# A change to a kernel

A Trainium2 kernel in Tile. Each change is traced through the code before it is run; then its result is given, and at the end why.

## The inputs

From the reference program:

~~~python
D_MODEL = 1024
BATCH = 1
SEQ = 256
DEPTH = 2
D_MIX = D_MODEL
D_CONV = D_MIX // 4
D_LRU = D_MIX // 4
D_ATTN = D_MIX // 2
CONV_KERNEL = 31
LRU_HEADS = 4
LRU_HEAD_DIM = D_LRU // LRU_HEADS
LRU_CONV = 4
LRU_C = 8.0
HEAD_DIM = 64
N_Q_HEADS = D_ATTN // HEAD_DIM
N_KV_HEADS = 2
GQA_REP = N_Q_HEADS // N_KV_HEADS
KV_DIM = N_KV_HEADS * HEAD_DIM
WINDOW = 128
BLOCK = 128
REL_BUCKETS = 32
REL_MAX_DIST = 128
D_FF = 2816
ALPHA = (2.0 * DEPTH) ** 0.25
BETA = (8.0 * DEPTH) ** -0.25
LN_EPS = 1e-5
D_IN = 2 * D_CONV + 2 * D_LRU + D_ATTN + 2 * KV_DIM
DEPTH_2 = 1
GRID_W = 64
CTX_LEN = 256
ATT_HEADS = 8
ATT_KV_HEADS = 2
ATT_GROUPS = ATT_HEADS // ATT_KV_HEADS
ATT_DIM = ATT_HEADS * HEAD_DIM
KV_DIM_2 = ATT_KV_HEADS * HEAD_DIM
ROPE_BASE = 10000.0
ATT_SCALE = HEAD_DIM ** -0.5
NEG_INF = -1e30
RWKV_HEADS = 8
RWKV_DIM = RWKV_HEADS * HEAD_DIM
DECAY_LORA = 64
ICL_LORA = 64
GATE_LORA = 128
GN_EPS = 64e-5
N_EXPERTS = 32
TOP_K = 4
D_EXPERT = D_MODEL
SWIGLU_LIMIT = 7.0
def setup_inputs(seed=0):
    out = dict(first_inputs(seed))
    for name, value in second_inputs(seed + 1).items():
        if name != "x":
            out[name + "_2"] = value
    return out
def setup_inputs(seed=0):
    import zlib
    import numpy as np
    out = dict(_drawn_inputs(seed))
    spreads = {}
    factors = {'conv_dw_b': 3.121,
     'conv_ln_b': 4.797,
     'lru_ba': 6.479,
     'lru_bx': 8.0,
     'attn_sinks': 8.0,
     'g_post_ffn_2': 4.015,
     'att_sinks_2': 8.0,
     'w2_f_2': 3.088,
     'ln_x_b_2': 3.653,
     'b_router_2': 2.857,
     'b_gate_up_2': 8.0,
     'b_down_2': 8.0}
    for name, (base, spread) in spreads.items():
        noise = np.random.default_rng([zlib.crc32(name.encode()), seed]).standard_normal(out[name].shape)
        drawn = base * np.exp(spread * noise) if base else spread * noise
        out[name] = jnp.asarray(drawn.astype(out[name].dtype))
    for name, factor in factors.items():
        out[name] = (out[name] * factor).astype(out[name].dtype)
    return out
~~~

## The kernel

This version passes the check below. Parts that the changes do not touch are left out, as marked.

~~~python
import math
from contextlib import ExitStack
import numpy as np
import concourse.bass as bass
import concourse.tile as tile
from concourse import mybir
from concourse._compat import with_exitstack
F32 = mybir.dt.float32
F32R = mybir.dt.float32r
I32 = mybir.dt.int32
AF = mybir.ActivationFunctionType
ALU = mybir.AluOpType
AX = mybir.AxisListType
PSUM = bass.MemoryType.PSUM
P = 128
# ... lines 16 to 18 left out
NB = DFF // 256
ALPHA = (2.0 * DEPTH) ** 0.25
LN_EPS = 1e-5
RMS_EPS = 1e-6
GN_EPS = 64e-5
CK = 31
NEG = -1e30
# ... lines 26 to 32 stand in the diff
C_GPRE, C_N = 103, 111
class Ctx:
    pass
def bc(ap, n, axis):
    s = list(ap.shape)
    idx = [slice(None)] * len(s)
    idx.insert(axis, None)
    s.insert(axis, n)
    return ap[tuple(idx)].to_broadcast(s)
@with_exitstack
def program(ctx: ExitStack, tc: tile.TileContext, a, out, dbg=None, upto=99, only=None):
    nc = tc.nc
    dbg = dbg or {}
    def tpool(**k):
        return tc.tile_pool(reuse_waits="tile", **k)
    V, S, G, T = nc.vector, nc.scalar, nc.gpsimd, nc.tensor
    def dump(name, ap):
# ... lines 50 to 57 stand in the diff
    ident = const("ident", [P, P], src=a["ident"])
    def mm3(o, lh, ll, rh, rl, start, stop):
        T.matmul(o, lh, rh, start=start, stop=False)
        T.matmul(o, lh, rl, start=False, stop=False)
        T.matmul(o, ll, rh, start=False, stop=stop)
    def rstd_of(pool, ssum, scale, eps, tag, n=1):
        v = pool.tile([P, n], F32, name=tag + "v", tag=tag + "v")
        G.tensor_scalar(v, ssum, scale, eps, op0=ALU.mult, op1=ALU.add)
        r = pool.tile([P, n], F32, name=tag + "r", tag=tag + "r")
        G.tensor_tensor(r, v, mhalf[:, :n], op=ALU.pow)
# ... lines 68 to 79 stand in the diff
            self.srcs, self.stg, self.hl, self.ahead = srcs, stg, hl, ahead
            self.n = 0
            self.t = {}
        def ensure(self, i):
            while self.n < min(i + 1, len(self.srcs)):
                src = self.srcs[self.n]
                w = src.shape[-1]
                f = self.stg.tile([P, 2048], F32, name="wst", tag="wst")
                nc.sync.dma_start(f[:, :w], src)
                h = self.hl.tile([P, 2048], F32R, name="wh", tag="wh")
                S.copy(h[:, :w], f[:, :w])
                l = self.hl.tile([P, 2048], F32R, name="wl", tag="wl")
                V.tensor_tensor(l[:, :w], f[:, :w], h[:, :w].bitcast(F32), op=ALU.subtract)
# ... lines 93 to 97 left out
    def second_consts(pool):
# ... lines 99 to 111 left out
        V.tensor_scalar(k.h, cc[:, C_W0:C_W0 + 16], 0.5, None, op0=ALU.mult)
        k.ka = pool.tile([P, 2, 4], F32, name="kah")
        V.tensor_scalar(k.ka[:, 0], cc[:, C_KA:C_KA + 4], 0.5, None, op0=ALU.mult)
        V.tensor_scalar(k.ka[:, 1], k.ka[:, 0], -1.0, 1.0, op0=ALU.mult, op1=ALU.add)
        k.mu0 = pool.tile([P, 15], F32, name="mu0")
        V.tensor_tensor(k.mu0, cc[:, C_MP:C_MP + 15], cc[:, C_MN:C_MN + 15], op=ALU.add)
        V.tensor_scalar(k.mu0, k.mu0, -1.0, 1.0, op0=ALU.mult, op1=ALU.add)
        return k
    def normed_T(pool, pst, xt, mod, dst_h, dst_l):
# ... lines 121 to 129 left out
        for c in range(8):
            ps = pst.tile([P, 512], F32, name="tp", tag="tp")
            for t in range(2):
                T.transpose(ps[:, t * P:(t + 1) * P], xs[t][:, c * P:(c + 1) * P], ident)
            f = pool.tile([P, 256], F32, name="hch", tag="hch", bufs=2)
            V.tensor_scalar(f, ps[:, :256], modc[:, mod, 0, c:c + 1], modc[:, mod, 1, c:c + 1],
                            op0=ALU.mult, op1=ALU.add)
            S.copy(dst_h[:, c], f)
            V.tensor_tensor(dst_l[:, c], f, dst_h[:, c].bitcast(F32), op=ALU.subtract)
# ... lines 139 to 145 left out
    def proj_tok(ps, w, t, hh, hl_, n=256, off=0):
# ... lines 147 to 151 left out
    def shifted(pool, k2, ps, ch, dst):
# ... lines 153 to 155 left out
        S.activation(z[:, 1:257], ps, AF.Identity, bias=cc[:, C_BIN + ch:C_BIN + ch + 1])
        V.tensor_scalar(dst, z[:, 1:257], k2.mu0[:, ch:ch + 1], None, op0=ALU.mult)
        V.scalar_tensor_tensor(dst, z[:, 0:256], cc[:, C_MP + ch:C_MP + ch + 1], dst, op0=ALU.mult, op1=ALU.add)
        V.scalar_tensor_tensor(dst, z[:, 2:258], cc[:, C_MN + ch:C_MN + ch + 1], dst, op0=ALU.mult, op1=ALU.add)
    CH = dict(wl=0, al=1, k=2, v=6, r=10, gl=14)
    def wkv(pool, psb, pst, k2, f, s_in, s_out, yT):
# ... lines 162 to 165 left out
        V.tensor_tensor(kkr, f.kT, bc(cc[:, C_KK:C_KK + 4], 256, 2), op=ALU.mult)
# ... lines 167 to 174 left out
        S.activation(rn, rn, AF.Exp, scale=-0.5)
        kkn = pool.tile([P, 4, 256], F32, name="kkn")
        V.tensor_tensor(kkn, kkr, rn, op=ALU.mult)
        AR, BKT, M, kd = [], [], [], []
        PC = pool.tile([P, 2, 4, 4], F32, name="PC")
        for d in range(2):
# ... lines 181 to 232 left out
            for p in range(4):
                for h in range(2):
                    hs = slice(64 * h, 64 * h + 64)
# ... lines 236 to 317 left out
        for k in range(4):
            cs = (k, 3 - k)
# ... lines 320 to 344 left out
            for d in range(2):
                for p in range(4):
                    for h in range(2):
                        hs = slice(64 * h, 64 * h + 64)
                        T.matmul(ps[hs, d, p], BK[d][:, cs[d], p, hs], UV[d][:, cs[d], P * p + 64 * h:P * p + 64 * h + 64],
                                 start=True, stop=True)
            if k < 3 or s_out is not None:
                sn = s_out if k == 3 else sts[k % 2]
                for h in range(2):
                    hs = slice(64 * h, 64 * h + 64)
                    src = ps[hs]
                    if st is not None:
                        src = pool.tile([P, 2, 4, 64], F32, name="sa", tag="e0")[hs]
# ... lines 358 to 360 left out
            if yT is not None:
                py = psb.tile([P, 2, 4, 64], F32, name="wb", tag="wb")
                for d in range(2):
                    for p in range(4):
                        T.matmul(py[:, d, p], st[:, d, p].rearrange("q h i -> q (h i)"), AR[d][:, 4 * p + cs[d], 1],
                                 start=d == p == 0, stop=False, skip_group_check=True)
                        for h in range(2):
                            hs = slice(64 * h, 64 * h + 64)
# ... lines 369 to 485 left out
    def block1():
        KF, KM = 0.25 / ALPHA, 1.0 / ALPHA
        EPS = LN_EPS / (ALPHA * ALPHA)
        with ExitStack() as p1:
# ... lines 490 to 493 left out
            pgu = p1.enter_context(tpool(name="p1g", bufs=2, space=PSUM))
# ... lines 495 to 564 left out
            def ffn_ht(t):
                st = state[t]
                pt = pst.tile([P, 4, P], F32, name="tp", tag="tp")
# ... lines 568 to 573 left out
            def ffn_down(l, ph, t, b):
                st = state[t]
                if b == 0:
                    st.acc = pac.tile([P, 2, 512], F32, name="acc", tag="acc")
# ... lines 578 to 594 left out
            def mixer_consts(l):
# ... lines 596 to 629 left out
                m.hs = per.tile([P, 2, 256], F32, name="hs", tag="hs")
# ... lines 631 to 652 left out
            def conv_in(l, t):
# ... lines 654 to 658 left out
                pt = pst.tile([P, 4, P], F32, name="tp", tag="tp")
# ... lines 660 to 670 left out
            def conv_out(l, t):
                m, st = mx, state[t]
                pt = pst.tile([P, 4, P], F32, name="tp", tag="tp")
# ... lines 674 to 682 left out
                pt = pst.tile([P, 4, P], F32, name="tp", tag="tp")
# ... lines 684 to 692 left out
            def kv_in(l, t):
# ... lines 694 to 698 left out
                pt = pst.tile([P, 4, P], F32, name="tp", tag="tp")
# ... lines 700 to 702 left out
            def lru(l, t):
# ... lines 704 to 707 left out
                pt = pst.tile([P, 4, P], F32, name="tp", tag="tp")
# ... lines 709 to 752 left out
            def attn(l, t):
# ... lines 754 to 757 left out
                pt = pst.tile([P, 4, P], F32, name="tp", tag="tp")
# ... lines 759 to 762 left out
                W = P * (t + 1)
# ... lines 764 to 780 left out
                po = pst.tile([P, 4, P], F32, name="tp", tag="tp")
# ... lines 782 to 795 left out
                st.yh = per.tile([P, 8, P], F32R, name="yh", tag=f"xh{t}")
                st.yl = per.tile([P, 8, P], F32R, name="yl", tag=f"xl{t}")
                split(st.yh[:, 4:8], st.yl[:, 4:8], po)
                split(st.yh[:, 2:4], st.yl[:, 2:4], st.av[:, 2])
            def wout(l, t, i):
                st = state[t]
                if i == 3:
                    st.acc = pac.tile([P, 2, 512], F32, name="acc", tag="acc")
# ... lines 804 to 842 left out
    def block2(hf):
        with ExitStack() as p2:
# ... lines 845 to 939 left out
            with ExitStack() as pw:
# ... lines 941 to 945 left out
                for t in range(2):
                    po = pst.tile([P, 4, P], F32, name="tp", tag="tp")
                    for c in range(4):
# ... lines 949 to 951 left out
                        ob = P - P * t
# ... lines 953 to 965 left out
                        for g in range(2):
# ... lines 967 to 971 left out
                            (S.copy if g else V.tensor_copy)(pT, pp)
                            for b in range(4):
                                T.matmul(po[64 * g:64 * g + 64, c], vall[:, b, 64 * g:64 * g + 64], pT[:, b],
                                         start=b == 0, stop=b == 3)
                    S.copy(ah[:, :, t * P:(t + 1) * P], po)
                    V.tensor_tensor(al_[:, :, t * P:(t + 1) * P], po, ah[:, :, t * P:(t + 1) * P].bitcast(F32), op=ALU.subtract)
                g2 = ap_.tile([P, 512], F32, name="g2")
                nc.scalar.dma_start(g2, a["g2"])
                S.activation(gl, gl, AF.Tanh, scale=0.5)
                V.tensor_scalar(gl, gl, 1.0, 0.5, op0=ALU.add, op1=ALU.mult)
                ynT = ap_.tile([P, 4, 256], F32, name="ynT")
                for t in range(2):
                    ps = pst.tile([P, 4, P], F32, name="tp", tag="tp")
                    for p in range(4):
                        T.transpose(ps[:, p], yT[:, p, t * P:(t + 1) * P], ident)
# ... lines 987 to 991 left out
                    V.tensor_tensor(yc, pv, bc(st_[:, 0], 64, 2), op=ALU.subtract)
# ... lines 993 to 996 left out
                    V.tensor_tensor(yc, yc, bc(r, 64, 2), op=ALU.mult)
                    ps = pst.tile([P, 4, P], F32, name="tp", tag="tp")
                    ycf = yc.rearrange("q h i -> q (h i)")
                    for p in range(4):
                        T.transpose(ps[:, p], ycf[:, p * P:(p + 1) * P], ident)
                    for p in range(4):
                        V.tensor_scalar(ynT[:, p, t * P:(t + 1) * P], ps[:, p], cc[:, C_LW + p:C_LW + p + 1],
                                        cc[:, C_LB + p:C_LB + p + 1], op0=ALU.mult, op1=ALU.add)
                for p in range(4):
# ... lines 1006 to 1012 left out
                    S.copy(rh[:, p], o)
                    V.tensor_tensor(rl[:, p], o, rh[:, p].bitcast(F32), op=ALU.subtract)
            dump("atT", ah.bitcast(F32))
            dump("rwT", rh.bitcast(F32))
            with ExitStack() as pw:
                mp = pw.enter_context(tpool(name="p2m", bufs=1))
                stg = pw.enter_context(tpool(name="p2n", bufs=1))
                hlp = pw.enter_context(tpool(name="p2o", bufs=2))
# ... lines 1021 to 1023 left out
                for j in range(8):
                    ps = psb.tile([P, 2, 256], F32, name="wb", tag="wb")
                    h, l = stream.get(j // 2)
                    for i, (yh, yl) in enumerate(((ah, al_), (rh, rl))):
                        for k in range(4):
                            o = 256 * (4 * i + k) + P * (j % 2)
                            T.matmul(ps[:, i], h[:, o:o + P], yh[:, k], start=k == 0, stop=False)
                            T.matmul(ps[:, i], h[:, o:o + P], yl[:, k], start=False, stop=False)
                            T.matmul(ps[:, i], l[:, o:o + P], yh[:, k], start=False, stop=k == 3)
# ... lines 1033 to 1036 left out
                    S.copy(mh[:, j], m0[:, 0])
                    V.tensor_tensor(ml[:, j], m0[:, 0], mh[:, j].bitcast(F32), op=ALU.subtract)
                rows = mp.tile([P, 3, D], F32, name="rows")
                make_rows(mp, pst, "tp", [rows[:, i] for i in range(3)], range(3))
                acc = [[psb.tile([P, 512], F32, name="wb", tag="wb") for h in range(2)] for t in range(2)]
                for i in range(4):
                    h, l = stream.get(4 + i)
                    for t in range(2):
                        for c in range(2):
                            k = 2 * i + c
                            for hf_ in range(2):
                                o = 1024 * c + 512 * hf_
                                mm3(acc[t][hf_], mh[:, k, t * P:(t + 1) * P], ml[:, k, t * P:(t + 1) * P],
                                    h[:, o:o + 512], l[:, o:o + 512], k == 0, k == 7)
                for t in range(2):
                    ss = mp.tile([P, 2], F32, name="mss", tag="mss", bufs=2)
                    junk = mp.tile([P, 512], F32, name="junk", tag="junk", bufs=2)
                    for h in range(2):
                        S.activation(junk, acc[t][h], AF.Square, accum_out=ss[:, h:h + 1])
                    V.tensor_tensor(ss[:, 0:1], ss[:, 0:1], ss[:, 1:2], op=ALU.add)
                    r = rstd_of(mp, ss[:, 0:1], 1.0 / D, 4 * RMS_EPS, f"mr{t}")
                    for h in range(2):
                        s_ = slice(512 * h, 512 * h + 512)
                        V.scalar_tensor_tensor(hf[t][:, s_], acc[t][h], r, rows[:, 2, s_], op0=ALU.mult, op1=ALU.mult)
# ... lines 1061 to 1065 left out
                    V.scalar_tensor_tensor(hf[t], xf[t], r, rows[:, 1], op0=ALU.mult, op1=ALU.mult)
                    V.tensor_tensor(hf[t], hf[t], rows[:, 0], op=ALU.add)
                    dump(f"hf{t}", hf[t])
    def experts(hf, pool, wp):
        with ExitStack() as p3:
            px = ExitStack()
            pp = px.enter_context(tpool(name="p3p", bufs=1))
# ... lines 1073 to 1079 stand in the diff
            wr = pp.tile([P, 8, NE], F32, name="wr")
            nc.scalar.dma_start(wr, a["wrouter"])
            br = pp.tile([P, NE], F32, name="br")
            nc.scalar.dma_start(br, a["brouter"].to_broadcast([P, NE]))
            bgu = pp.tile([64, 2, 512], F32, name="bgu")
            nc.scalar.dma_start(bgu, a["bgu"])
            bgh = pool.tile([64, 2, 512], F32R, name="bgh")
            S.copy(bgh, bgu)
            bgl = pool.tile([64, 2, 512], F32R, name="bgl")
            V.tensor_tensor(bgl, bgu, bgh.bitcast(F32), op=ALU.subtract)
# ... lines 1090 to 1093 left out
            for t in range(2):
                hT = pp.tile([P, 8, P], F32, name="hfT", tag="hfT")
                for q in range(2):
                    ps = pms.tile([P, 4, P], F32, name="ms", tag="ms")
                    for c in range(4):
                        T.transpose(ps[:, c], hf[t][:, (4 * q + c) * P:(4 * q + c + 1) * P], ident)
                    (V.tensor_copy if q else S.copy)(hT[:, 4 * q:4 * q + 4], ps)
                ps = pms.tile([P, 512], F32, name="ms", tag="ms")
                for k in range(8):
                    T.matmul(ps[:, :NE], hT[:, k], wr[:, k], start=k == 0, stop=k == 7)
                lg = pp.tile([P, NE], F32, name="lg", tag="lg", bufs=2)
                V.tensor_tensor(lg, ps[:, :NE], br, op=ALU.add)
                mx = pp.tile([P, 8], F32, name="mx8", tag="mx8", bufs=2)
                V.max(mx, lg)
                s_ = pp.tile([P, NE], F32, name=f"sel{t}")
                ab = pp.tile([P, 1], F32, name="nab", tag="nab", bufs=2)
                eq = pp.tile([P, 2, NE], F32, name="eqs", tag="eqs", bufs=2)
# ... lines 1111 to 1113 left out
                V.tensor_scalar(eq[:, 0], lg, mx[:, 3:4], None, op0=ALU.is_equal)
                V.tensor_tensor_scan(eq[:, 1], ones[:, :NE], eq[:, 0], 0.0, op0=ALU.mult, op1=ALU.add)
# ... lines 1116 to 1124 left out
                V.memset(gt, 0.0)
                V.tensor_scalar(gt[:, :NE], lg, sm, None, op0=ALU.mult)
                gates.append(gt)
                sel.append(s_)
            pos, gh = [], []
            for t in range(2):
                ps = pms.tile([P, 512], F32, name="ms", tag="ms")
# ... lines 1132 to 1141 stand in the diff
                gh.append(h_)
            ps = pms.tile([P, 512], F32, name="ms", tag="ms")
            for t in range(2):
                T.matmul(ps[:, :NE], tri[:, 1], sel[t], start=t == 0, stop=t == 1)
            cnt = pool.tile([P, NE], I32, name="cnt")
            V.tensor_copy(cnt, ps[:, :NE])
            acc = [[pac.tile([P, 512], F32, name=f"ac{t}{h}") for h in range(2)] for t in range(2)]
            for t in range(2):
                ps = pms.tile([P, 512], F32, name="ms", tag="ms")
                T.transpose(ps[:, :P], gates[t], ident)
                gT = pp.tile([P, P], F32, name="gTt", tag="gTt")
                V.tensor_copy(gT, ps[:, :P])
                for h in range(2):
                    T.matmul(acc[t][h], gT, bdn[:, 512 * h:512 * h + 512], start=True, stop=False, skip_group_check=True)
# ... lines 1156 to 1164 stand in the diff
                return ob
            def gather(xg, oh):
                n = xg.shape[2]
                for q in range(2):
                    ps = pms.tile([P, 4, n], F32, name="ms", tag="ms")
                    for c in range(4):
                        for t in range(2):
                            cc_ = (4 * q + c) * P
                            T.matmul(ps[:, c], hf[t][:, cc_:cc_ + P], oh[t], start=t == 0, stop=t == 1)
                    S.copy(xg[:, 4 * q:4 * q + 4], ps)
            def up(pl, xg, ob, W, r, bufs):
                ps = pgu.tile([P, 512], F32, name="eg", tag="eg")
                T.matmul(ps, ob.rearrange("p a s -> p (a s)"), bgh[:, r], start=True, stop=False, skip_group_check=True)
                T.matmul(ps, ob.rearrange("p a s -> p (a s)"), bgl[:, r], start=False, stop=False, skip_group_check=True)
                for k in range(8):
                    for j in range(2):
# ... lines 1181 to 1186 stand in the diff
                S.activation(th, gg, AF.Tanh, scale=0.5 * 1.702)
                uu = pl.tile([P, 256], F32, name="uu", tag="uu", bufs=bufs)
                V.tensor_scalar(uu, ps[:, 256:], 7.0, -7.0, op0=ALU.min, op1=ALU.max)
                V.scalar_tensor_tensor(gg, th, 1.0, gg, op0=ALU.add, op1=ALU.mult)
                V.scalar_tensor_tensor(gg, uu, 1.0, gg, op0=ALU.add, op1=ALU.mult)
                return gg
            def turn(hT, h, r):
                pt = pms.tile([P, 512], F32, name="ms", tag="ms")
                for j in range(2):
                    T.transpose(pt[:, j * P:(j + 1) * P], h[:, j * P:(j + 1) * P], ident)
                S.copy(hT[:, r], pt[:, :256].rearrange("p (j b s) -> p j b s", j=2, b=2))
            def down(hT, W, flip):
                ps = pgu.tile([P, 512], F32, name="eg", tag="eg")
                for k in range(8):
                    r, b, j = k // 4, (k // 2) % 2, k % 2
                    for c in range(2):
                        w = W[8 + 2 * (c ^ flip) + k // 4]
                        T.matmul(ps[64 * c:64 * c + 64], hT[:, r, j, b], w[:, 512 * (k % 4):512 * (k % 4) + 512],
                                 start=k == 0, stop=k == 7)
                return ps
            def prepare(q):
                if 2 * q >= NE:
                    return None
                x = Ctx()
                x.oh = [pool.tile([P, 3 * SLOTS], F32, name="oh", tag="oh", bufs=4) for t in range(2)]
                pick(x.oh, 2 * q, 0, slice(0, SLOTS))
                pick(x.oh, 2 * q, 0, slice(2 * SLOTS, 3 * SLOTS))
                pick(x.oh, 2 * q + 1, 0, slice(SLOTS, 2 * SLOTS))
                x.ob = [one(pool, 2 * q + i, 4) for i in range(2)]
                x.xg = pool.tile([P, 8, P], F32, name="xg", tag="xg", bufs=1)
                gather(x.xg, [o[:, :P] for o in x.oh])
                return x
            def slots(x, q):
                ps = pms.tile([P, 4, P], F32, name="ms", tag="ms")
                pg = pms.tile([P, 512], F32, name="ms", tag="ms")
                for v in range(2):
                    for t in range(2):
                        T.transpose(ps[:, 2 * v + t], x.oh[t][:, SLOTS * v:SLOTS * v + P], ident)
                    for t in range(2):
                        T.matmul(pg[:, 2 * v:2 * v + 2], x.oh[t][:, SLOTS * v:SLOTS * v + P], gh[t][:, 2 * q:2 * q + 2],
                                 start=t == 0, stop=t == 1)
                x.sT = pool.tile([P, 4, P], F32R, name="sT", tag="sT", bufs=1)
                V.tensor_copy(x.sT, ps)
                x.gs = pool.tile([P, 4], F32, name="gs", tag="gs", bufs=1)
                V.tensor_copy(x.gs, pg[:, :4])
                x.yh = pool.tile([P, 2, 512], F32R, name="eyh", tag="eyh", bufs=1)
                x.yl = pool.tile([P, 2, 512], F32R, name="eyl", tag="eyl", bufs=1)
            def put(x, ps, i):
                for h in range(2):
                    rs = slice(64 * (h ^ i), 64 * (h ^ i) + 64)
                    g = x.gs[rs, 2 * h + i:2 * h + i + 1]
                    S.activation(x.yh[rs, h], ps[rs], AF.Copy, scale=g)
                    V.scalar_tensor_tensor(x.yl[rs, h], ps[rs], g, x.yh[rs, h].bitcast(F32), op0=ALU.mult, op1=ALU.subtract)
            def scatter(x, last):
                for t in range(2):
                    for h in range(2):
# ... lines 1243 to 1248 stand in the diff
                xg = mpool.tile([P, 8, SLOTS], F32, name="xg", tag="xg")
                gather(xg, oh)
# ... lines 1251 to 1260 stand in the diff
                for t in range(2):
                    T.matmul(ps[:, 256:257], oh[t], gh[t][:, e:e + 1], start=t == 0, stop=t == 1)
                sT = mpool.tile([P, 2, P], F32R, name="sT", tag="sT")
# ... lines 1264 to 1286 stand in the diff
                    i = len(Ws)
                    w = wp.tile([P, 2048], F32, name="ew", tag="ew")
                    nc.sync.dma_start(w, a["wexp"][i // 12, i % 12])
                    Ws[i] = w
            load(NWE)
            x, prev = prepare(0), None
            for e in range(NE):
                q, i = divmod(e, 2)
                W = [Ws.get(12 * e + j) for j in range(12)]
                xg = x.xg[:, :, SLOTS * i:SLOTS * i + SLOTS]
                h0 = up(pool, xg, x.ob[i], W, 0, 2)
                if i == 0 and prev is not None:
                    scatter(prev, False)
                h1 = up(pool, xg, x.ob[i], W, 1, 2)
                hT = pool.tile([P, 2, 2, 2, SLOTS], F32, name="eT", tag="eT", bufs=2)
                turn(hT, h0, 0)
                if i == 0:
                    slots(x, q)
                else:
# ... lines 1306 to 1316 stand in the diff
            scatter(prev, True)
            pm_.close()
            pool = p3.enter_context(tpool(name="p3q", bufs=1))
            grow = pool.tile([P, D], F32, name="gmoe")
            make_rows(pool, pms, "ms", [grow], [3])
            for t in range(2):
                ss = pool.tile([P, 2], F32, name="oss", tag="oss", bufs=2)
                o = pool.tile([P, D], F32, name="orow", tag="orow", bufs=2)
                for h in range(2):
                    S.activation(o[:, 512 * h:512 * h + 512], acc[t][h], AF.Square, accum_out=ss[:, h:h + 1])
                V.tensor_tensor(ss[:, 0:1], ss[:, 0:1], ss[:, 1:2], op=ALU.add)
                r = rstd_of(pool, ss[:, 0:1], 1.0 / D, RMS_EPS, f"or{t}")
                for h in range(2):
                    s_ = slice(512 * h, 512 * h + 512)
                    V.scalar_tensor_tensor(o[:, s_], acc[t][h], r, grow[:, s_], op0=ALU.mult, op1=ALU.mult)
                V.tensor_tensor(o, o, xf[t], op=ALU.add)
                nc.sync.dma_start(out[0, t * P:(t + 1) * P], o)
    with ExitStack() as p3:
        pool = p3.enter_context(tpool(name="p3", bufs=1))
        hf = [pool.tile([P, D], F32, name=f"hf{t}") for t in range(2)]
        if only == 3:
            for t in range(2):
                nc.sync.dma_start(hf[t], a["t_hf"][t])
                nc.sync.dma_start(xf[t], a["t_xf"][t])
            nc.sync.dma_start(mods, a["t_mods"])
        else:
            block2(hf)
# ... lines 1344 to 1350 stand in the diff
            experts(hf, ep, wp)
def perm_heads():
    return np.concatenate([np.arange(64) + 64 * (g * 4 + c) for c in range(4) for g in range(2)])
def rel_bucket():
    qi = np.arange(128)[:, None]
    kj = np.arange(256)[None, :]
    dist = np.maximum(qi - kj + 128, 0)
    large = 16 + (np.log(np.maximum(dist, 1).astype(np.float32) / np.float32(16)) / np.float32(math.log(128 / 16))
                  * np.float32(16)).astype(np.int32)
    return np.where(dist < 16, dist, np.minimum(large, 31)), (qi - kj + 128 >= 0) & (qi - kj + 128 < 128)
def cols(v):
    return np.ascontiguousarray(np.asarray(v).reshape(-1, 128).T)
def layout(i):
# ... lines 1364 to 1366 left out
    o["ident"] = np.eye(128, dtype=f)
    o["x"] = i["x"][0]
    gu = np.stack([i["ffn_w_gate"], i["ffn_w_up"]], 3).reshape(DEPTH, 2, 2, 4, 128, 2, NB, 256)
    o["wgu"] = np.ascontiguousarray(gu.transpose(0, 1, 6, 2, 4, 3, 5, 7)).reshape(DEPTH, 2, NB, 2, 128, 2048)
    wd = i["ffn_w_down"].reshape(DEPTH, 2, NB, 2, 128, 1024)
    o["wd"] = np.ascontiguousarray(wd.transpose(0, 1, 2, 4, 3, 5)).reshape(DEPTH, 2, NB, 128, 2048)
    ph = perm_heads()
    w = i["w_in"][:, :, np.concatenate([np.arange(1024), 1024 + ph, np.arange(1536, 1792)])]
    o["win"] = np.ascontiguousarray(w[:, :, :1536].reshape(DEPTH, 2, 4, 128, 3, 512).transpose(0, 4, 1, 3, 2, 5)).reshape(DEPTH, 6, 128, 2048)
    o["win6"] = np.ascontiguousarray(w[:, :, 1536:].reshape(DEPTH, 8, 128, 256).transpose(0, 2, 1, 3)).reshape(DEPTH, 128, 2048)
    w = i["w_out"][:, np.concatenate([np.arange(512), 512 + ph])].reshape(DEPTH, 4, 2, 128, 1024)[:, ::-1]
    o["wout"] = np.ascontiguousarray(w.transpose(0, 1, 3, 2, 4)).reshape(DEPTH, 4, 128, 2048)
# ... lines 1379 to 1383 left out
    assert mc.shape[1] == MC_N
    o["mc"] = np.ascontiguousarray(mc.reshape(DEPTH, MC_N, 2, 128).transpose(0, 3, 2, 1))
    lw = np.zeros((DEPTH, 128, 2, 2, 128), f)
    for g in range(2):
        for j in range(2):
            s_ = slice(64 * j, 64 * j + 64)
# ... lines 1390 to 1395 left out
    o["abias"] = np.ascontiguousarray(np.where(valid[:, None, :], i["rel_bias"][bucket][:, :, hp].transpose(0, 2, 1), f(NEG)))
    o["ctx"] = i["ctx_2"][0]
    cT = np.zeros((128, 8, 32), f)
    cT[:, :, 0] = cols(i["c_2"][0])
    cT[:, :, 1] = cols(i["c_ctx_2"])
    o["cT"] = cT
    w = i["w_ada_2"][0].reshape(8, 128, 3, 2048)
    o["wada"] = np.ascontiguousarray(w.transpose(2, 0, 1, 3))
    b = i["b_ada_2"][0].reshape(3, 4, 512)
    o["bada"] = np.ascontiguousarray(np.repeat(b.transpose(1, 0, 2), 32, axis=0))
# ... lines 1406 to 1409 left out
    o["grow"] = np.stack([i["g_pre_ffn_2"][0], i["g_post_mix_2"][0], i["g_post_ffn_2"][0]])
    ph = perm_heads()
    att, rw, gt = np.arange(768), 768 + np.arange(1920), 2688 + np.arange(2048)
# ... lines 1413 to 1416 left out
    o["win2"] = np.ascontiguousarray(w.transpose(2, 1, 0, 3)).reshape(19, 128, 2048)
    b_in = i["b_in_2"][0]
    shift_order = np.concatenate([np.arange(1536, 1792), np.arange(512, 1536), np.arange(0, 512), np.arange(1792, 1920)])
# ... lines 1420 to 1423 left out
    o["cc"] = np.ascontiguousarray(np.concatenate([cols(v) for v in vec], axis=1))
    assert o["cc"].shape[1] == C_N
# ... lines 1426 to 1431 left out
    o["bones"] = np.kron(np.eye(2, dtype=f), np.ones((64, 64), f))
    s, t = np.arange(128)[:, None] % 64, np.arange(64)[None, :]
    o["cmask"] = np.stack([np.stack([s < t, s <= t], 1), np.stack([s > t, s >= t], 1)], 1).astype(f)
    row = np.repeat(np.arange(4, dtype=f), 64)
    col = np.tile(np.arange(64, dtype=f), 4)
    inv = (f(10000.0) ** (-np.arange(0, 32, 2, dtype=f) / f(32))).astype(f)
    tab = np.zeros((2, 256, 2, 2, 16), f)
    for r, x in enumerate((row, col)):
        ang = (x[:, None] * inv[None, :]).astype(f)
        tab[0, :, r] = np.cos(ang)[:, None]
        tab[1, :, r, 0] = -np.sin(ang)
        tab[1, :, r, 1] = np.sin(ang)
    o["rope"] = np.ascontiguousarray(tab.reshape(2, 2, 128, 64).transpose(2, 1, 0, 3))
    q, k = np.arange(128)[:, None], np.arange(128)[None, :]
    o["amask"] = np.stack([np.where(k <= q, 0, NEG), np.where(k >= q, 0, NEG)], 1).astype(f)
    o["sinks2"] = i["att_sinks_2"][:, hp]
    o["g2"] = i["g2_2"][0]
# ... lines 1449 to 1455 stand in the diff
    b = i["b_gate_up_2"][0].reshape(NE, 2, 2, 256, 2).transpose(2, 0, 1, 4, 3)
    o["bgu"] = np.ascontiguousarray(b).reshape(64, 2, 512)
    b = np.zeros((128, D), f)
    b[:NE] = i["b_down_2"][0]
    o["bdn"] = b
    we = np.empty((NE, 12, 128, 4, 512), f)
    gu = i["w_gate_up_2"][0].reshape(NE, 2, 4, 128, 4, 256, 2)
    we[:, :8] = gu.transpose(0, 4, 1, 3, 2, 6, 5).reshape(NE, 8, 128, 4, 512)
    we[:, 8:] = i["w_down_2"][0].reshape(NE, 2, 4, 128, 2, 512).transpose(0, 4, 1, 3, 2, 5).reshape(NE, 4, 128, 4, 512)
    o["wexp"] = we.reshape(NE, 12, 128, 2048)
    return o
def kernel(**inputs):
# ... lines 1468 to 1471 left out
    aps = {k: nc.dram_tensor(f"in_{k}", v.shape, mybir.dt.from_np(v.dtype), kind="ExternalInput").ap() for k, v in arrays.items()}
# ... lines 1473 to 1477 left out
~~~

## The check

Each version is built for the chip and then run in the instruction-level simulator with its race detector on. The run must end, and the outputs must be finite and agree with the reference within bounds. A version can fail by a data race, a semaphore race, a deadlock, NaN or inf, wrong values, a read of memory that it has not written, or a refusal by the build. The simulator fills memory that was never written with NaN and refuses most reads of bytes that still belong to an earlier tile. Tile gives a tile its slot at its first write; tiles of one tag take their slots in the order in which the code first writes them, while other ready work may be reordered; a deadlock over slots is found when the kernel is built.

## Change 1, to the kernel above

~~~diff
--- before.py
+++ after.py
@@ -26,7 +26,8 @@
 KAP = -0.5 * math.exp(-0.5)
 NE = 32
 SLOTS = 64
-NWE = 14
+BASE = (0, 64, 96, 160, 224)
+NWE = 15
 MC_CW, MC_CB, MC_G, MC_B, MC_LW, MC_LB, MC_BA, MC_BX, MC_LAM, MC_N = 0, 31, 32, 33, 34, 38, 39, 40, 41, 42
 C_BIN, C_MP, C_MN = 0, 37, 52
 C_W0, C_A0, C_KK, C_KA, C_RK, C_LW, C_LB = 67, 75, 83, 87, 91, 95, 99
@@ -50,8 +51,10 @@
         if name in dbg:
             nc.sync.dma_start(dbg[name], ap)
     consts = ctx.enter_context(tpool(name="consts", bufs=1))
-    def const(name, shape, dt=F32, src=None):
-        t = consts.tile(shape, dt, name=name)
+    early = ExitStack()
+    consts2 = early.enter_context(tpool(name="consts2", bufs=1, side="right"))
+    def const(name, shape, dt=F32, src=None, pool=None):
+        t = (pool or consts).tile(shape, dt, name=name)
         if src is not None:
             nc.sync.dma_start(t, src)
         return t
@@ -68,12 +71,12 @@
         return r
     mhalf = const("mhalf", [P, 8])
     V.memset(mhalf, -0.5)
-    modc = const("modc", [P, 3, 8, 8])
+    modc = const("modc", [P, 3, 8, 8], pool=consts2)
     mods = const("mods", [P, 3, 512])
-    S0 = const("S0", [P, 2, 4, 2, 64])
-    kctx = const("kctx", [P, 256])
-    vall = const("vall", [P, 4, P])
-    cc = const("cc", [P, C_N], src=a["cc"])
+    S0 = const("S0", [P, 2, 4, 2, 64], pool=consts2)
+    kctx = const("kctx", [P, 256], pool=consts2)
+    vall = const("vall", [P, 4, P], pool=consts2)
+    cc = const("cc", [P, C_N], src=a["cc"], pool=consts2)
     xf = [const(f"xf{t}", [P, D]) for t in range(2)]
     class Stream:
         def __init__(self, srcs, stg, hl, ahead):
@@ -1073,7 +1076,7 @@
             pac = p3.enter_context(tpool(name="p3a", bufs=1, space=PSUM))
             pgu = p3.enter_context(tpool(name="p3g", bufs=2, space=PSUM))
             pms = p3.enter_context(tpool(name="p3m", bufs=2, space=PSUM))
-            iota = pool.tile([P, P], F32, name="iota")
+            iota = pool.tile([P, 2, P], F32, name="iota")
             nc.scalar.dma_start(iota, a["iota"])
             tri = pp.tile([P, 2, P], F32, name="tri")
             nc.scalar.dma_start(tri, a["tri"])
@@ -1132,10 +1135,10 @@
                 T.matmul(ps[:, :NE], tri[:, 0], sel[t], start=True, stop=t == 0)
                 if t:
                     T.matmul(ps[:, :NE], tri[:, 1], sel[0], start=False, stop=True)
-                po = pool.tile([P, 4, NE], F32, name=f"pos{t}")
+                po = pool.tile([P, len(BASE), NE], F32, name=f"pos{t}")
                 V.scalar_tensor_tensor(po[:, 0], ps[:, :NE], 1.0, sel[t], op0=ALU.add, op1=ALU.mult)
-                for g in (3, 2, 1, 0):
-                    V.tensor_scalar(po[:, g], po[:, 0], -1.0 - SLOTS * g, None, op0=ALU.add)
+                for g in reversed(range(len(BASE))):
+                    V.tensor_scalar(po[:, g], po[:, 0], -1.0 - BASE[g], None, op0=ALU.add)
                 pos.append(po)
                 h_ = pool.tile([P, NE], F32, name=f"gh{t}")
                 V.tensor_scalar(h_, gates[t][:, :NE], 0.5, None, op0=ALU.mult)
@@ -1156,9 +1159,9 @@
             px.close()
             pm_ = ExitStack()
             mpool = pm_.enter_context(tpool(name="p3x", bufs=1))
-            def pick(o, e, g, cols):
+            def pick(o, e, g, cols, narrow=0):
                 for t in range(2):
-                    V.tensor_scalar(o[t][:, cols], iota[:, :o[t][:, cols].shape[1]], pos[t][:, g, e:e + 1], None, op0=ALU.is_equal)
+                    V.tensor_scalar(o[t][:, cols], iota[:, narrow, :o[t][:, cols].shape[1]], pos[t][:, g, e:e + 1], None, op0=ALU.is_equal)
             def one(pl, e, bufs):
                 ob = pl.tile([64, 2, SLOTS], F32R, name="ob", tag="ob", bufs=bufs)
                 V.tensor_copy(ob, bc(ident[0:64, e:e + 33:32], SLOTS, 2))
@@ -1181,6 +1184,8 @@
                         w = W[4 * r + 2 * j + k // 4]
                         T.matmul(ps[64 * j:64 * j + 64], xg[:, k], w[:, 512 * (k % 4):512 * (k % 4) + 512],
                                  start=False, stop=k == 7, skip_group_check=True)
+                return swiglu(pl, ps, bufs)
+            def swiglu(pl, ps, bufs):
                 gg = pl.tile([P, 256], F32, name="gg", tag="gg", bufs=2)
                 V.tensor_scalar(gg, ps[:, :256], 7.0, None, op0=ALU.min)
                 th = pl.tile([P, 256], F32, name="eth", tag="eth", bufs=bufs)
@@ -1243,6 +1248,46 @@
                         T.matmul(acc[t][h], x.sT[:, 2 * h + t], x.yh[:, h], start=False, stop=False, skip_group_check=True)
                         T.matmul(acc[t][h], x.sT[:, 2 * h + t], x.yl[:, h], start=False, stop=last, skip_group_check=True)
             hTo = mpool.tile([P, 3, 2, 2, 2, SLOTS], F32, name="hTo")
+            hTn = mpool.tile([P, 2, P], F32, name="hTn")
+            def narrow_up(e, g, W):
+                oh = [mpool.tile([P, SLOTS], F32, name="oh", tag="oh", bufs=2) for t in range(2)]
+                pick(oh, e, g, slice(0, 32), 1)
+                xg = mpool.tile([P, 8, SLOTS], F32, name="xg", tag="xg")[:, :, :32]
+                gather(xg, [o[:, :32] for o in oh])
+                ob = mpool.tile([64, 2, 4, 32], F32R, name="obn", tag="obn")
+                for r in range(2):
+                    V.tensor_copy(ob[:, r, 2 * r:2 * r + 2], bc(ident[0:64, e:e + 33:32], 32, 2))
+                    V.tensor_copy(ob[:, r, 2 - 2 * r:4 - 2 * r], ident[0:64, 64:128].rearrange("p (j s) -> p j s", j=2))
+                ps = pgu.tile([P, 512], F32, name="eg", tag="eg")
+                for r in range(2):
+                    o_ = ob[:, r].rearrange("p a s -> p (a s)")
+                    T.matmul(ps, o_, bgh[:, r], start=r == 0, stop=False, skip_group_check=True)
+                    T.matmul(ps, o_, bgl[:, r], start=False, stop=False, skip_group_check=True)
+                for k in range(8):
+                    for b in range(4):
+                        T.matmul(ps[32 * b:32 * b + 32], xg[:, k], W[2 * b + k // 4][:, 512 * (k % 4):512 * (k % 4) + 512],
+                                 start=False, stop=k == 7, skip_group_check=True, tile_position=(0, 32 * b))
+                h = swiglu(mpool, ps, 1)
+                pt = pms.tile([P, 512], F32, name="ms", tag="ms")
+                for j in range(2):
+                    T.transpose(pt[:, j * P:(j + 1) * P], h[:, j * P:(j + 1) * P], ident)
+                S.copy(hTn, pt[:, :256].rearrange("p (j x) -> p j x", j=2))
+            def narrow_down(e, g, W):
+                sT, gs = slots_of(e, g, 1)
+                ps = pgu.tile([P, 512], F32, name="eg", tag="eg")[:, :256]
+                for k in range(8):
+                    for c in range(4):
+                        o = 512 * (k % 4) + 256 * (c % 2)
+                        T.matmul(ps[32 * c:32 * c + 32], hTn[:, k % 2, 32 * (k // 2):32 * (k // 2) + 32],
+                                 W[8 + 2 * (c // 2) + k // 4][:, o:o + 256], start=k == 0, stop=k == 7,
+                                 tile_position=(0, 32 * c))
+                yh, yl = parts(ps, gs)
+                for t in range(2):
+                    for c in range(4):
+                        cs = slice(32 * c, 32 * c + 32)
+                        o = acc[t][c // 2][:, 256 * (c % 2):256 * (c % 2) + 256]
+                        for y in (yh, yl):
+                            T.matmul(o, sT[cs, t], y[cs], start=False, stop=False, skip_group_check=True, tile_position=(32 * c, 0))
             def more_up(e, g, W):
                 oh = [mpool.tile([P, SLOTS], F32, name="oh", tag="oh", bufs=2) for t in range(2)]
                 pick(oh, e, g, slice(0, SLOTS))
@@ -1251,10 +1296,10 @@
                 ob = one(mpool, e, 1)
                 h = [up(mpool, xg, ob, W, r, 1) for r in range(2)]
                 for r in range(2):
-                    turn(hTo[:, g - 1], h[r], r)
-            def more_down(e, g, W):
+                    turn(hTo[:, g - 2], h[r], r)
+            def slots_of(e, g, narrow):
                 oh = [mpool.tile([P, P], F32, name="oh2", tag="oh2", bufs=2) for t in range(2)]
-                pick(oh, e, g, slice(0, P))
+                pick(oh, e, g, slice(0, P), narrow)
                 ps = pms.tile([P, 512], F32, name="ms", tag="ms")
                 for t in range(2):
                     T.transpose(ps[:, t * P:(t + 1) * P], oh[t], ident)
@@ -1264,23 +1309,27 @@
                 V.tensor_copy(sT, ps[:, :256].rearrange("p (t x) -> p t x", t=2))
                 gs = mpool.tile([P, 1], F32, name="gs", tag="gs")
                 V.tensor_copy(gs, ps[:, 256:257])
-                ps = down(hTo[:, g - 1], W, 0)
-                yh = mpool.tile([P, 512], F32R, name="eyh", tag="eyh")
+                return sT, gs
+            def parts(ps, gs):
+                n = ps.shape[1]
+                yh = mpool.tile([P, 512], F32R, name="eyh", tag="eyh")[:, :n]
                 S.activation(yh, ps, AF.Copy, scale=gs)
-                yl = mpool.tile([P, 512], F32R, name="eyl", tag="eyl")
+                yl = mpool.tile([P, 512], F32R, name="eyl", tag="eyl")[:, :n]
                 V.scalar_tensor_tensor(yl, ps, gs, yh.bitcast(F32), op0=ALU.mult, op1=ALU.subtract)
+                return yh, yl
+            def more_down(e, g, W):
+                sT, gs = slots_of(e, g, 0)
+                yh, yl = parts(down(hTo[:, g - 2], W, 0), gs)
                 for t in range(2):
                     for h in range(2):
                         hs = slice(64 * h, 64 * h + 64)
-                        T.matmul(acc[t][h], sT[hs, t], yh[hs], start=False, stop=False, skip_group_check=True)
-                        T.matmul(acc[t][h], sT[hs, t], yl[hs], start=False, stop=False, skip_group_check=True)
-            def further(n, f, e, W):
-                with tc.If(n > SLOTS):
-                    f(e, 1, W)
-                    with tc.If(n > 2 * SLOTS):
-                        f(e, 2, W)
-                        with tc.If(n > 3 * SLOTS):
-                            f(e, 3, W)
+                        for y in (yh, yl):
+                            T.matmul(acc[t][h], sT[hs, t], y[hs], start=False, stop=False, skip_group_check=True)
+            def further(n, narrow, f, e, W, g=1):
+                if g < len(BASE):
+                    with tc.If(n > BASE[g]):
+                        (narrow if g == 1 else f)(e, g, W)
+                        further(n, narrow, f, e, W, g + 1)
             Ws = {}
             def load(n):
                 while len(Ws) < min(n, 12 * NE):
@@ -1306,11 +1355,11 @@
                     nxt = prepare(q + 1)
                 turn(hT, h1, 1)
                 n = nc.values_load(cnt[0:1, e:e + 1], min_val=0, max_val=256)
-                further(n, more_up, e, W)
+                further(n, narrow_up, more_up, e, W)
                 load(12 * e + 8 + NWE)
                 W = [Ws.get(12 * e + j) for j in range(12)]
                 put(x, down(hT, W, i), i)
-                further(n, more_down, e, W)
+                further(n, narrow_down, more_down, e, W)
                 load(12 * e + 12 + NWE)
                 if i:
                     prev, x = x, nxt
@@ -1344,7 +1393,9 @@
         if upto < 3:
             for t in range(2):
                 nc.sync.dma_start(out[0, t * P:(t + 1) * P], hf[t])
+            early.close()
             return
+        early.close()
         with ExitStack() as pw:
             ep = pw.enter_context(tpool(name="p3e", bufs=1))
             wp = pw.enter_context(tpool(name="p3w", bufs=NWE))
@@ -1449,7 +1500,7 @@
     wu = np.concatenate([i["w_up_att_2"][0][ph], i["w_up_rwkv_2"][0]]).reshape(8, 128, 4, 256)
     o["wup"] = np.ascontiguousarray(wu.transpose(2, 1, 0, 3)).reshape(4, 128, 2048)
     o["wout2"] = np.ascontiguousarray(i["w_out_2"][0].reshape(4, 2, 128, 1024).transpose(0, 2, 1, 3)).reshape(4, 128, 2048)
-    o["iota"] = np.ascontiguousarray(np.broadcast_to(np.tile(np.arange(64, dtype=f), 2), (128, 128)))
+    o["iota"] = np.ascontiguousarray(np.broadcast_to(np.stack([np.arange(128) % 64, np.arange(128) % 32]).astype(f), (128, 2, 128)))
     o["tri"] = np.stack([q < k, np.ones((128, 128))], 1).astype(f)
     o["wrouter"] = np.ascontiguousarray(i["w_router_2"][0].reshape(8, 128, NE).transpose(1, 0, 2))
     o["brouter"] = i["b_router_2"]
~~~

### Trace

1. Hunks in order.
- Constants: `BASE = (0, 64, 96, 160, 224)`; `NWE` 14 to 15, the bufs of `p3w`, tag `ew`.
- New pool `consts2`, `side="right"`, holding `modc`, `S0`, `kctx`, `vall`, `cc`.
- `iota` becomes [P, 2, P].
- `pos{t}` becomes [P, 5, NE], offsets `-1.0 - BASE[g]`.
- `pick` gains `narrow`, the `iota` row.
- `swiglu` is split out of `up`.
- New `hTn`, `narrow_up`, `narrow_down`: tags `oh`, `xg`, `obn`, `eg`, `ms`, writes into `acc`, 32-wide slices.
- `hTo` index `g - 2`; `slots_of` and `parts` are split out of `more_down`.
- `further` recurses over `BASE`; its callers pass the narrow functions.
- `early.close()` before `experts`.
- Host `iota`: rows `% 64` and `% 32`.

2. Slot ranges. `pos[:, g]` is rank minus `BASE[g]`; an unselected token gives `-1 - BASE[g]`, which never matches. g=0 is written last, so `po[:, 0]` is intact for g=4..1. Coverage: g=0 ranks 0-63, g=1 (narrow, iota 0-31) 64-95, g=2 96-159, g=3 160-223, g=4 224-287. Guards `n > 64, 96, 160, 224` open exactly when the first rank of the group exists. `hTo[:, g - 2]` gives 0, 1, 2, inside its size of 3.

3. Is a `consts2` tile read after `early.close()`? The printed `experts` code names `mods` (through `make_rows`, presumably), `xf`, `mhalf` and `ident`, all kept in `consts`. `cc`, `vall` and `modc` appear only outside `experts`. The body of `make_rows` is left out. `consts2` closes while the later pool `p3` is still open; it is the only pool opened with `side="right"`. What the builder demands there the Trainium skill does not say.

4. Space. One more `ew` slot is 2048·4 = 8192 bytes. Further growth: `iota` 512, `pos` 2·128 = 256, `hTn` 1024, `obn` 2·4·32·4 = 1024; total 11008. Freed: `modc` 768, `S0` 2048, `kctx` 1024, `vall` 2048, `cc` 444; total 6332. Net growth is 4676 bytes. Fifteen slots take 122880 bytes; the whole total cannot be formed from the printed lines.

5. Weight ring. `load(NWE)` issues tiles 0-14. At e=0 `load(8 + 15)` issues 15-22, which reuse the slots of 0-7, last read by `up` and `narrow_up`/`more_up`, all earlier in code. `load(27)` issues 23-26 on the slots of 8-11, after `narrow_down`. At e=5, `load(83)` ends at tile 82, slot of 67 = 60+7; `load(87)` ends at 86, slot of 71. At e=31 the cap of 384 holds. Each wait points backward, so no slot cycle forms. `narrow_up` reads `W[0..7]` only, present at every e.

6. `narrow_up` inputs. `pick` writes `oh[:, 0:32]`, and `gather` reads `o[:, :32]`. With n=32, `gather` writes PSUM [P, 4, 32] and copies into `xg[:, 0:4]`, `xg[:, 4:8]`; the unwritten columns 32-63 of `xg` are never read. Two `oh` tiles live with `bufs=2`.

7. Bias. `ob[:, r, 2r:2r+2]` takes `ident[0:64, e:e+33:32]`, columns e and e+32. The other half takes `ident[0:64, 64:128]`, all zero for rows 0-63. Both halves are written for r=0 and r=1. Output partition block a = 2r+j receives `bgh[32j+e, r]`. In `up`, block j with `bgh[:, r]` pairs with `W[4r + 2j + k//4]`. Here block b uses `W[2b + k//4]`, and 2(2r+j) = 4r+2j. Bias and weights agree. The first matmul has `start=True` over 128 partitions and 512 columns; every later one adds, the zero half adding 0.

8. Column tiles. `ps[32b:32b+32]` with `tile_position=(0, 32b)` matches the output start partition, and operands start at partition 0. The four writes go to four different quadrants of one bank, so they do not collide.

9. `hTn`. The transpose of `h[:, jP:(j+1)P]` gives feature row p, column 32b+s; hidden index is 256b + 128j + p. In `down`, chunk k has block 2r+b' = k//2 and j = k%2. `hTn[:, k % 2, 32*(k//2):+32]` is the same chunk: k=0 block 0, k=5 block 2 with j=1, k=7 block 3. `hTn` is written under `n > 64` and read under the same guard.

10. `narrow_down` first product. `W[8 + 2*(c//2) + k//4]` at offset `512*(k%4) + 256*(c%2)` yields output columns 256c to 256c+255 in quadrant c. Four groups each use `start=k == 0` in one bank; the clear covers only the quadrant written, 32 partitions, so c=1 leaves the bits of c=0 set. `oh2` with `iota % 32` repeats the slot four times, so `sT` and `gs` hold slot p%32 on partition p. `parts` reads only `[:, :256]`, all written. Values are right.

11. The scatter into `acc`. `T.matmul(o, sT[cs, t], y[cs], ..., tile_position=(32 * c, 0))` is a row tile: K=32 at partition 32c, output over all 128 partitions. `o = acc[t][c // 2][:, 256*(c%2):+256]`. `acc[t][h]` is [P, 512] fp32, one 2 KiB bank. For t=0: c=0 row tile 0, bank of `acc[0][0]`, columns 0-255; c=1 row tile 32, the same bank, columns 256-511; c=2 and c=3, row tiles 64 and 96, share `acc[0][1]`. Do adjacent row tiles write one bank and quadrant together? The `yl` matmul of c=0 is followed at once by the `yh` matmul of c=1. The Trainium skill, "PSUM — Partial Sum Buffer", states that different row tiles may not access one bank at once, that software must order them, and that disjoint addresses in one bank × quadrant still collide, measured as an error at four or more columns.

12. What orders them? The Trainium skill, "TensorE: Matmul & The Clock Gate", states that matmuls start and end in program order yet run concurrently in distinct row groups, a few nanoseconds apart. Order of start is therefore no separation. Tile gives two TensorE instructions queue order only, and no line puts a wait between c=0 and c=1. `more_down` avoids this: rows 0-63 write `acc[t][0]`, rows 64-127 write `acc[t][1]`. The new loop has an unordered pair in one bank.

13. Is it reached? 256 tokens × 4 / 32 experts is a mean of 32. The branch needs one count above 64. The counts themselves are not printed, so entry is likely and not certain.

14. Weighing. Indices, bias, ring and coverage close in steps 2 and 5-10. The space total and the pool close order stay unformed and give no printed fault. The one fault shown is the pair of row-tile writes into one `acc` bank, met at the first expert with more than 64 tokens, on every schedule, or earlier should the builder check it. The forecast is a PSUM bank conflict.

Verdict before the run: it fails with a data race (chance of passing: 40 in 100).

### Result

The version failed with a data race.

~~~text
PsumBankConflict: PSUM bank conflict (core 0): PE WRITE(ac00_12282) and the earlier PE WRITE(ac00_12282) both use PSUM bank 0, partitions 0-31, and nothing orders them: the earlier instruction is PE instruction #7644 and engine PE is only synchronized with PE instructions through #7639. PSUM collision: two Tensor Engine matmuls from different row tiles (stationary operands at SBUF partitions 0 and 32, tiling mode 32x128) write the same PSUM bank quadrant (partitions 0-127 and 0-127) without ordering. The PE array runs different row tiles of one tiling mode concurrently; on trn2 this is NRT error 1004 (PSUM_COLLISION) at 4 or more fp32 columns per matmul and silently wrong sums at 1-2 columns.
Prior Instruction I-16386 :  PE Matmult wait:S[DVE_49]>=2300 out=[dt.float32@ac00_12282_set:[[512, 128], [1, 256]]] in=[dt.float32r@eyl_16383_set:[[512, 32], [1, 256]], dt.float32r@sT_16344_set:[[256, 32], [1, 128]]] start_tensor_calc=False stop_tensor_calc=False tile_size=(32, 128) tile_position=(0, 0) 
Current Instruction I-16387 :  PE Matmult out=[dt.float32@ac00_12282_set+256:[[512, 128], [1, 256]]] in=[dt.float32r@eyh_16381_set+16384:[[512, 32], [1, 256]], dt.float32r@sT_16344_set+8192:[[256, 32], [1, 128]]] start_tensor_calc=False stop_tensor_calc=False tile_size=(32, 128) tile_position=(32, 0) 
~~~

## Trying a fix

Steps 11 and 12 found it: I-16386 is `yl` of c=0 (rows 0-31), I-16387 `yh` of c=1 (rows 32-63, +256), both in `ac00`; PE #7644 lies beyond synchronized #7639. Each `acc` bank needs one row tile, as `more_down` gives; zeroed off-diagonal halves allow it.

~~~diff
--- before.py
+++ after.py
@@ -1275,18 +1275,18 @@
             def narrow_down(e, g, W):
                 sT, gs = slots_of(e, g, 1)
-                ps = pgu.tile([P, 512], F32, name="eg", tag="eg")[:, :256]
+                ps = pgu.tile([P, 512], F32, name="eg", tag="eg")
+                V.memset(ps, 0.0)
                 for k in range(8):
                     for c in range(4):
                         o = 512 * (k % 4) + 256 * (c % 2)
-                        T.matmul(ps[32 * c:32 * c + 32], hTn[:, k % 2, 32 * (k // 2):32 * (k // 2) + 32],
+                        T.matmul(ps[32 * c:32 * c + 32, 256 * (c % 2):256 * (c % 2) + 256], hTn[:, k % 2, 32 * (k // 2):32 * (k // 2) + 32],
                                  W[8 + 2 * (c // 2) + k // 4][:, o:o + 256], start=k == 0, stop=k == 7,
                                  tile_position=(0, 32 * c))
                 yh, yl = parts(ps, gs)
                 for t in range(2):
-                    for c in range(4):
-                        cs = slice(32 * c, 32 * c + 32)
-                        o = acc[t][c // 2][:, 256 * (c % 2):256 * (c % 2) + 256]
+                    for h in range(2):
+                        hs = slice(64 * h, 64 * h + 64)
                         for y in (yh, yl):
-                            T.matmul(o, sT[cs, t], y[cs], start=False, stop=False, skip_group_check=True, tile_position=(32 * c, 0))
+                            T.matmul(acc[t][h], sT[hs, t], y[hs], start=False, stop=False, skip_group_check=True)
             def more_up(e, g, W):
                 oh = [mpool.tile([P, SLOTS], F32, name="oh", tag="oh", bufs=2) for t in range(2)]
~~~

Rows 0-63 now write only `acc[t][0]` and rows 64-127 only `acc[t][1]`, the pattern of `more_down`. Each 32-row block fills its own 256 columns and adds zero in the others; `start` clears bits, so the memset zeros survive. No SBUF is added. The risks are the checker's view of a memset before column-tile groups and a later fault hidden until now; both look small. Chance of passing: 86 in 100.

The patched version passed the check.

The pass confirms that each `acc` bank now takes one row tile from `narrow_down`, and that the zeros in `ps` outlast `start`; the patched version was not run on a chip. The patch cures the fault and puts no wait between the matmuls of the scatter; the matmuls into `ps` now follow the memset. It gives up the 32-row tiles of the scatter for 64-row ones in which each row adds zeros in half of the columns. "Each `acc` bank needs one row tile": two ordered by a wait would also do.

## Why change 1 failed

The rule is the one that the PSUM page cited in step 11 and the message give: different row tiles of one tiling mode run concurrently and may not write one bank × quadrant unordered, even at disjoint columns. Before the change the row-tiled writes of `more_down` kept to it, as rows 0-63 and rows 64-127 go to different banks.

A chip would be harmed: with 256 columns per matmul, that page and the message give error 1004 (not run on a chip).

The trace in hindsight. Steps 11 and 12 decided it.

Step 4 is false at "`S0` 2048": 2·4·2·64·4 = 4096 bytes, so the freed total is 8380, not 6332, and the net growth 2628, not 4676.

Step 3 rested on left-out lines ("through `make_rows`, presumably"; "the only pool opened with"). Step 13 called entry likely, since the counts were not printed.

The runs settle the open doubts: the kernel built, so space and the early close of `consts2` were accepted, and some expert exceeded 64 tokens, since the scatter of `narrow_down` ran. The patched version passed, so no further fault that the check can find was hidden behind this one.

To carry over. When a change adds matmuls with different row positions, set by the start partitions of the operands in SBUF (which `tile_position` must match), work out the PSUM bank and quadrants each one writes. Two row tiles of one tiling mode writing one bank × quadrant need a wait or an explicit drain between them or separate banks or quadrants, or must be merged into one row tile as here; disjoint columns and queue order do not separate them.
